# A change to a kernel

A Trainium2 kernel in raw Bass. Each change is traced through the code before it is run; then its result is given, and at the end why.

## The inputs

From the reference program:

~~~python
D_MODEL = 1024
BATCH = 1
SEQ = 256
DEPTH = 2
POOL_GROUPS = 4
POOL_GROUP_DIM = 64
POOL_WINDOWS = (2, 4, 8, 16)
D_POOL = POOL_GROUPS * POOL_GROUP_DIM
D_CONV = 256
CONV_WIDTH = 31
N_HEADS = 8
N_KV_HEADS = 2
HEAD_DIM = 64
D_ATTN = N_HEADS * HEAD_DIM
D_KV = N_KV_HEADS * HEAD_DIM
IDX_HEADS = 8
IDX_DIM = 64
TOPK_MAX = 256
Q_BLOCK = 128
ROPE_THETA = 10000.0
N_BRANCH = 3
IN_SIZES = (D_POOL, 2 * D_CONV, D_ATTN, D_KV, D_KV, IDX_HEADS * IDX_DIM, IDX_DIM, IDX_HEADS, N_BRANCH * D_MODEL)
D_IN = sum(IN_SIZES)
D_FF = 2816
FFN_CONV_WIDTH = 3
LN_EPS = 1e-5
DEEPNORM_ALPHA = (2 * DEPTH) ** 0.25
DEEPNORM_BETA = (8 * DEPTH) ** -0.25
DEPTH_2 = 4
GRID_W = 64
CTX_LEN = 256
N_MIXERS = 3
MIX_WIDTH = D_MODEL
A_HEADS = 16
A_KV_HEADS = 4
A_GROUP = A_HEADS // A_KV_HEADS
A_IN = A_HEADS * HEAD_DIM + 2 * A_KV_HEADS * HEAD_DIM + MIX_WIDTH
B_HEADS = MIX_WIDTH // HEAD_DIM
WIN_H = 8
WIN_W = 16
B_IN = 3 * B_HEADS * HEAD_DIM + MIX_WIDTH
C_V_DIM = 2 * HEAD_DIM
def setup_inputs(seed=0):
    out = dict(first_inputs(seed))
    for name, value in second_inputs(seed + 1).items():
        if name != "x":
            out[name + "_2"] = value
    return out
def setup_inputs(seed=0):
    import zlib
    import numpy as np
    out = dict(_drawn_inputs(seed))
    spreads = {}
    factors = {'b_in': 5.788,
     'conv_dw_b': 7.286,
     'conv_ln_g': 8.0,
     'conv_ln_b': 8.0,
     'ffn_dw_b': 6.487,
     'norm_g_2': 8.0,
     'ada_b_2': 7.906,
     'a_q_g_2': 8.0,
     'a_k_g_2': 8.0,
     'b_q_g_2': 8.0,
     'b_k_g_2': 8.0,
     'b_rpb_2': 8.0,
     'c_q_g_2': 8.0,
     'c_k_g_2': 8.0,
     'c_lam_q1_2': 64.0,
     'c_lam_k1_2': 64.0,
     'c_lam_q2_2': 7.067,
     'c_lam_k2_2': 8.0,
     'c_subln_g_2': 8.0}
    for name, (base, spread) in spreads.items():
        noise = np.random.default_rng([zlib.crc32(name.encode()), seed]).standard_normal(out[name].shape)
        drawn = base * np.exp(spread * noise) if base else spread * noise
        out[name] = __import__('jax').numpy.asarray(drawn.astype(out[name].dtype))
    for name, factor in factors.items():
        out[name] = (out[name] * factor).astype(out[name].dtype)
    return out
~~~

## The kernel

This version passes the check below. Parts that the changes do not touch are left out, as marked.

~~~python
from contextlib import ExitStack
import math
import concourse.bass as bass
import numpy as np
from concourse import mybir
P = 128
D = 1024
KC = D // P
T = 256
C = 256
N2 = T + C
DEPTH = 2
# ... lines 13 to 18 left out
FC = D_FF // P
NG = 3 * KC
TOPK = 64
ALPHA = (2 * DEPTH) ** 0.25
LN_EPS = 1e-5
EPS = 1e-6
NEG = -1e30
TAKEN = -3e38
KINDS = "ABCA"
# ... lines 28 to 48 left out
def const_layout():
    at, out = 0, {}
    def put(name, w):
        nonlocal at
# ... lines 53 to 59 left out
    for l in range(DEPTH):
# ... lines 61 to 67 left out
    for L in range(DEPTH2):
        put(f"qg{L}", 1); put(f"kg{L}", 1)
    put("lam", 4 * HD); put("subln", 1)
    return out, at
CL, NC_COLS = const_layout()
N_TILES = DEPTH * (5 + 1 + 4 + 2 + 5 + NG + KC + KC + 2 * FC + FC) + DEPTH2 * 24 + sum(
    2 * n_kv_chunks(k) + 3 * KC for k in KINDS)
def tile_plan():
    plan, at = "", {}
    def put(name, l, kinds):
        nonlocal plan
# ... lines 79 to 81 left out
    for l in range(DEPTH):
# ... lines 83 to 90 left out
    for L, kind in enumerate(KINDS):
# ... lines 92 to 102 left out
def build_program(nc, wall, consts, pos, x_in, ctx_in, nbias, y_out):
    F = mybir.dt.float32
# ... lines 105 to 109 left out
    with ExitStack() as stack:
# ... lines 111 to 144 left out
        half = arena[:, 15360:15360 + DEPTH * (4 + NG + 2)].rearrange("p (l n) -> p l n", l=DEPTH)
# ... lines 146 to 148 left out
        sq = sb("sq", [P, 4, N2])
        sq8 = sq[:, :, :].rearrange("p a (b t) -> p (a b) t", b=2)
# ... lines 151 to 158 left out
        pt = sb("pt", [P, 2, N2])
# ... lines 160 to 163 left out
        osb = scratch[:, 2 * N2:4 * N2].rearrange("p (a t n) -> p a t n", a=2, t=4)
# ... lines 165 to 181 left out
        yev = pt
# ... lines 183 to 185 left out
        NBm = small[:, 0:8]
        MX = small[:, 8:16]
        SUM = small[:, 16:24]
        RC = small[:, 24:32]
        RCL = small[:, 32:40]
        RQ = small[:, 40:56]
        RQP = small[:, 56:72]
        OSS = small[:, 72:76]; OSP = small[:, 76:80]; ORS = small[:, 80:84]
        M8 = small[:, 84:92]
        LAM = small[:, 92:100]
        PW = small[:, 100:116]
        EPC = small[:, 116:120]
        OSM = small[:, 124:128]
        GS = small[:, 120:121]
        gb = [psum(f"gemm{i}") for i in range(3)]
        sbk = [psum(f"score{i}") for i in range(2)]
        tb = psum("tbank")
        ob = psum("obank")
        st = psum("stat")
        def cc(name, i=0, n=1):
            o, _ = CL[name]
            return cst[:, o + i:o + i + n]
        def cw(name):
            o, w = CL[name]
            return cst[:, o:o + w]
        ident = cw("ident")
        names = """ss_used pads consts_in pos_in x_in ctx_in bias_in0 bias_in1 bias_in2 bias_in3 out_done
            hi_ready split_done h_hi_ready h_full h_ctx ada_gate gated_split bank_read act_step dve_step pool_step dve_setup pool_setup rope_args rope_tab c_tanh c_ready half_ready
            mean_ready centred squared var_ready sq_summed rstd_ready normed h_ready r_ready x2_ready x2_sq ada_evac ada_row ada_col
            raw_ready shuffled sin_mul roped raw_used vw_evac v1_ready
            conv_ab conv_in conv_done cmean conv_centred csq cvar crstd conv_n conv_t yconv_ready
            pool_in pool_mixed pool_mm ypool_ready
# ... lines 218 to 224 stand in the diff
        def lo_parts(eng, who, last, state):
            while state["lo"] <= min(last, N_TILES - 1):
                t = state["lo"]
                state["lo"] += 1
                if PLAN[t] == who:
                    q = int(SPLIT_NO[t])
                    eng.wait_ge(S["hi_ready"], q + 1)
                    eng.tensor_tensor(w_lo[:, q % SPLITS, :, :], ring[:, t % RING, :, :], w_hi[:, q % SPLITS, :, :].bitcast(F), ALU.subtract)\
                        .then_inc(slot_used[t % RING], 1)
        block = stack.enter_context(nc.Block())
        def units(kind, need_ctx):
            tiles = (0, 1, 2) if need_ctx else (0, 1)
            if kind == "C":
                return [(t, m) for t in tiles for m in range(2)]
            return [(t, hh) for hh in range(2) for t in tiles]
        def lag(kind):
            return 2 if kind == "C" else 1
        def turn_step(kind):
            return 4 if kind == "C" else 2
        def closes(kind, u):
            return kind != "C" or u[1] == 1
        def kbase(L):
            return sum(n_kv_chunks(KINDS[i]) for i in range(L))
        def vbase(L):
            return kbase(L)
        def rbase(L):
            return 10 * DEPTH + kbase(L) + KC * L
        def turned(R):
            return R - (kbase(2) - kbase(1) + KC if R >= rbase(2) else 0)
        def n_units(L):
# ... lines 255 to 260 stand in the diff
        def wait_scores_read(eng, s):
            if s < 0:
                return
            if s < 16 * DEPTH:
                l, i = s // 16, s % 16
                if i < 8:
                    eng.wait_ge(S["s_relu"], 8 * l + i + 1)
                else:
                    eng.wait_ge(S["exp_done"], 8 * l + i - 8 + 1)
            else:
                eng.wait_ge(S["exp_done"], s - 16 * DEPTH + 8 * DEPTH + 1)
        @block.sync
        def _(sp):
            sp.dma_start(r1[:, :, :], x_in).then_inc(S["x_in"], 16)
            sp.dma_start(cst[:, :], consts).then_inc(S["consts_in"], 16)
            sp.dma_start(posi, pos).then_inc(S["pos_in"], 16)
            for s in range(RING):
                sp.dma_start(ring[:, s, :, :], wall[s].rearrange("p (k n) -> p k n", k=KC)).then_inc(wslot[s], 16)
# ... lines 279 to 292 left out
        def _(pe):
# ... lines 294 to 358 left out
            def layer_norm(i):
# ... lines 360 to 375 left out
                if i < 2 * DEPTH:
                    n["h"] += 1
            def block1(l):
# ... lines 379 to 396 left out
                for i in range(NG):
# ... lines 398 to 424 left out
                    if 0 <= u - 1 < 8:
                        v = u - 1
                        s = l * 16 + 8 + v
                        pe.wait_ge(S["exp_done"], l * 8 + v + 1)
# ... lines 429 to 431 left out
                    if 0 <= u - 1 < 8:
                        v = u - 1
                        a = HD * (v % 2)
                        pe.wait_ge(S["t_read"], n["t"])
# ... lines 436 to 439 left out
                        pb = pt[:, v % 2, :]
# ... lines 441 to 502 left out
            def transpose_bank(src, blocks):
                if n["t"]:
                    pe.wait_ge(S["t_read"], n["t"])
                for j in range(blocks):
                    ins = pe.transpose(tb[:, j * P:(j + 1) * P], src(j), ident)
                ins.then_inc(S["t_ready"], 1)
                n["t"] += 1
            def block2(L):
                kind, need_ctx = KINDS[L], L < DEPTH2 - 1
                nk = n_kv_chunks(kind)
                NQ = N2 if need_ctx else T
                for m in range(KC):
                    pe.wait_ge(S["x2_sq"], L * KC + m + 1)
                    ins = pe.matmul(st[:, :], cw("ones_d"), sq[:, m % 4, :], start=(m == 0), stop=(m == KC - 1))
# ... lines 517 to 521 left out
                def ones_head(j):
# ... lines 523 to 525 left out
                    pe.matmul(st[:, :], cw("ones_head"), sq[:, j % 2, :], start=True, stop=True).then_inc(S["ss_ready"], 1)
# ... lines 527 to 542 left out
                def q_sums(c):
# ... lines 544 to 548 left out
                    for t in range(NQ // P):
                        ins = pe.matmul(st[:, 2 * t:2 * t + 2], sq[:, 2 + c % 2, t * P:(t + 1) * P], cw("ind_head"), start=True, stop=True)
# ... lines 551 to 555 left out
                us = units(kind, need_ctx)
                NU = len(us)
                def scores(c, u):
                    t, a = us[u][0], HD * us[u][1]
# ... lines 560 to 568 left out
                    else:
                        pe.matmul(bk[:, 0:C], q[:, 2 * P:3 * P], kT[a:a + HD, kc, T:N2], start=True, stop=True)
                        ins = pe.matmul(bk[:, C:2 * C], q[:, 3 * P:4 * P], kT[a:a + HD, kc, T:N2], start=True, stop=True)
# ... lines 572 to 574 left out
                def to_keys(c, u):
                    U = c * NU + u
                    if kind == "C":
                        pe.wait_ge(S["comb_ready"], (c * NU + u) // 2 + 1)
                    else:
                        pe.wait_ge(S["exp_done"], ebase(L) + U + 1)
                    src = eb[:, (U // 2) % 2, :] if kind == "C" else pr[:, U % 3, :]
                    transpose_bank(lambda j: src[:, j * P:(j + 1) * P], 4)
                    turned_at[c, u] = n["t"]
                def values(c, u):
                    t, hh = us[u]
                    g = (c * NU + u) // 2 if kind == "C" else c * NU + u
                    pe.wait_ge(S["t_read"], turned_at[c, u])
                    pe.wait_ge(S["o_read"], n["o"])
                    if c == 0 and (u < 2):
                        pe.wait_ge(S["v_ready"], vbase(L) + nk)
                    W = P if kind == "C" else HD
                    col = {"A": ((c // 4) * 2 + hh) * HD, "B": (2 * c + hh) * HD, "C": c * P}[kind]
                    pb = pt[:, g % 2, :]
# ... lines 594 to 603 left out
                def out_to_features(c):
                    pe.wait_ge(S["osb_ready"], L * KC + c + 1)
                    transpose_bank(lambda j: osb[:, c % 2, j, :], NQ // P)
                OT, lags = turn_step(kind), lag(kind)
                past = [None] * 4
                for c in range(KC):
# ... lines 610 to 618 left out
                    spot, parts = 0, NU if kind == "C" else 2 * NU
                    def gemm_part():
                        nonlocal spot
# ... lines 622 to 624 left out
                    for u in range(NU):
                        scores(c, u)
                        gemm_part()
                        past = [(c, u)] + past[:3]
                        if past[lags] and closes(kind, us[past[lags][1]]):
                            to_keys(*past[lags])
                        if kind != "C":
                            gemm_part()
                        if past[lags + 1] and closes(kind, us[past[lags + 1][1]]):
                            values(*past[lags + 1])
                        if u == OT and c:
                            out_to_features(c - 1)
                        if u == NU - 2 and c + 1 < KC:
                            q_sums(c + 1)
                last = [(KC - 1, u) for u in range(NU) if closes(kind, us[u])]
# ... lines 640 to 661 left out
            for l in range(DEPTH):
# ... lines 663 to 667 left out
        def _(act):
            n = dict(tile=0, g=0, step=0, ada=0, row=0, hi=0)
            def seq(ins):
                n["step"] += 1
                ins.then_inc(S["act_step"], 1)
                act.wait_ge(S["act_step"], n["step"])
# ... lines 674 to 684 left out
            def hi_parts(last):
                while n["hi"] <= min(last, N_TILES - 1):
                    t = n["hi"]
                    n["hi"] += 1
                    if PLAN[t] != "R":
# ... lines 690 to 693 left out
                        act.activation(w_hi[:, q % SPLITS, :, :], ring[:, t % RING, :, :], ACT.Copy).then_inc(S["hi_ready"], 1)
            def ada_row_out():
                b = op(4)
                seq(act.activation(ada_rows[0:2, n["row"] % 2, :], b[0:2, :], ACT.Copy))
                act.sem_inc(S["bank_read"], 1)
                act.sem_inc(S["ada_row"], 1)
                n["row"] += 1
            def ada_columns_out():
# ... lines 702 to 705 left out
                seq(act.activation(ada[:, :, :, :].rearrange("p l m v -> p (l m v)")[:, r * 8:(r + 1) * 8], b[:, 0:8], ACT.Copy))
                act.sem_inc(S["bank_read"], 1)
                act.sem_inc(S["ada_evac"], 1)
# ... lines 709 to 715 left out
            def layer_norm(i, b_name):
                for m in range(KC):
                    act.wait_ge(S["centred"], i * KC + m + 1)
                    act.activation(sq8[:, m, :], d1[:, m, :], ACT.Square).then_inc(S["squared"], 1)
# ... lines 720 to 722 left out
                seq(act.activation(rstd[:, 0:T], lnv[:, 0:T], ACT.Exp, scale=-0.5))
                act.activation(zh[:, 0, 0:T], rstd[:, 0:T], ACT.Square).then_inc(S["rstd_ready"], 1)
                fill(FILL[i] - 1)
                for m in range(KC):
                    act.wait_ge(S["normed"], i * KC + m + 1)
                    if i < 2 * DEPTH:
# ... lines 729 to 731 left out
            def block1(l):
                def plain(name, j, k):
# ... lines 734 to 739 left out
                    act.sem_inc(S["bank_read"], 1)
# ... lines 741 to 744 left out
                seq(act.activation(pt[:, 0, 0:272], b[:, 0:272], ACT.Copy))
                act.sem_inc(S["bank_read"], 1)
                act.sem_inc(S["vw_evac"], 1)
                for j in range(2):
                    b = op()
                    seq(act.activation(zt[:, j, 0:T], b[:, 0:T], ACT.Identity, bias=half[:, l, 2 * j:2 * j + 1], scale=0.5))
                    act.sem_inc(S["bank_read"], 1)
                    b = op()
                    seq(act.activation(zt[:, j, T:2 * T], b[:, 0:T], ACT.Tanh, bias=half[:, l, 2 * j + 1:2 * j + 2], scale=0.5))
                    act.sem_inc(S["bank_read"], 1)
                    act.sem_inc(S["conv_ab"], 1)
                for j in range(2):
                    b = op()
                    seq(act.activation(upool[:, j, 16:16 + T], b[:, 0:T], ACT.Identity, bias=cc(f"b_pool{l}", j)))
                    act.sem_inc(S["bank_read"], 1)
                act.sem_inc(S["pool_in"], 1)
# ... lines 761 to 763 left out
                for i in range(NG):
# ... lines 765 to 772 left out
                    if 0 <= u < 8:
                        U = 8 * l + u
                        act.wait_ge(S["s_max"], U + 1)
                        for t, (a, z) in enumerate(((0, P), (P, 3 * P))):
                            ins = act.activation(pr[:, u % 3, a:z], e1[:, u % 2, a:z], ACT.Exp, bias=NBm[:, 2 * (u % 4) + t:2 * (u % 4) + t + 1],
                                                 accum_out=SUM[:, 2 * (u % 4) + t:2 * (u % 4) + t + 1])
                        ins.then_inc(S["exp_done"], 1)
                    b = op()
                    act.activation(gates[:, i, :], b[:, 0:T], ACT.Tanh, bias=half[:, l, 4 + i:5 + i], scale=0.5)\
                        .then_inc(S["bank_read"], 1)
                    if i == 8:
                        act.wait_ge(S["pool_mm"], l + 1)
                        for j in range(2):
                            ins = act.activation(ypool[:, j, :], ob[:, j * T:(j + 1) * T], ACT.Copy, scale=cc(f"pool_s{l}", j))
                        ins.then_inc(S["ypool_ready"], 1)
                    if i == 9:
                        act.wait_ge(S["conv_centred"], l + 1)
                        for j in range(2):
                            ins = act.activation(sq8[:, j, :], cacc[:, j, :], ACT.Square)
                        ins.then_inc(S["csq"], 1)
                    if i == 10:
                        act.wait_ge(S["cvar"], l + 1)
                        seq(act.activation(lnv[:, 0:T], st[:, T:2 * T], ACT.Ln, bias=EPC[:, 0:1]))
                        seq(act.activation(rstd[:, 0:T], lnv[:, 0:T], ACT.Exp, scale=-0.5))
                        act.activation(zh[:, 0, 0:T], rstd[:, 0:T], ACT.Square).then_inc(S["crstd"], 1)
                    if i == 21:
                        act.wait_ge(S["conv_n"], l + 1)
                        for j in range(2):
                            act.activation(zt[:, j, 0:T], cacc[:, j, :], ACT.Tanh, bias=half[:, l, 4 + NG + j:5 + NG + j], scale=0.5)
                            ins = act.activation(zt[:, j, T:2 * T], cacc[:, j, :], ACT.Identity, bias=half[:, l, 4 + NG + j:5 + NG + j], scale=0.5)
                        ins.then_inc(S["conv_t"], 1)
                for m in range(KC):
# ... lines 805 to 808 left out
                    act.activation(yev[:, m % 2, :], b[:, :], ACT.Copy, scale=0.5).then_inc(S["bank_read"], 1)
                    n["g"] += 1
                    b = gb[(n["g"] - 1) % 3]
                    seq(act.activation(mev[:, m % 2, 0:T], b[:, 0:T], ACT.Copy, scale=0.5))
                    act.sem_inc(S["bank_read"], 1)
                    act.sem_inc(S["y_evac"], 1)
# ... lines 815 to 818 left out
                for j in range(FC):
                    J = l * FC + j
                    for v in range(2):
# ... lines 822 to 825 left out
                        act.activation(fst[:, e, :], b[:, 0:T], ACT.Identity, bias=cc(f"ffn_b{l}", v * FC + j),
                                       scale=cc(f"ffn_w{l}", 3 * (v * FC + j) + 2)).then_inc(S["ff_evac"], 1)
# ... lines 828 to 834 left out
            def ff_tanh(J):
# ... lines 836 to 838 left out
                act.activation(sbk[J % 2][:, 0:T], fst[:, 2 * (J % 3), :], ACT.Tanh, scale=0.5).then_inc(S["ff_tanh"], 1)
            def residual_chunk(l, which, m, tiles):
# ... lines 841 to 844 left out
                seq(act.activation(pt[:, m % 2, 0:T], b[:, 0:T], ACT.Copy))
                act.sem_inc(S["bank_read"], 1)
                act.sem_inc(S["mix_evac"], 1)
            def block2(L):
                kind, need_ctx = KINDS[L], L < DEPTH2 - 1
                nk = n_kv_chunks(kind)
                NQ = N2 if need_ctx else T
                us = units(kind, need_ctx)
                NU = len(us)
                act.preload_act_table_set("natural_log_exp_and_others")
                for m in range(KC):
# ... lines 856 to 862 left out
                    act.activation(sq[:, m % 4, :], x2[:, m, :], ACT.Square).then_inc(S["x2_sq"], 1)
                act.wait_ge(S["sq_summed"], (L + 1) * KC)
                seq(act.activation(lnv, st[:, :], ACT.Ln, bias=EPC[:, 1:2]))
                seq(act.activation(rstd[:, :], lnv, ACT.Exp, scale=-0.5))
                act.activation(zh[:, 0, :], rstd[:, :], ACT.Square).then_inc(S["rstd_ready"], 1)
                for m in range(KC):
                    act.wait_ge(S["normed"], (5 + L) * KC + m + 1)
                    act.activation(h2[:, m, 0:T], h2[:, m, 0:T], ACT.Identity, bias=ada[:, L, m, 0:1], scale=mod[:, m, 0:1])\
# ... lines 871 to 874 left out
                for m in range(KC):
                    act.wait_ge(S["h_ctx"], L * KC + m + 1)
                    act.activation(h_hi[:, m, :], h2[:, m, :], ACT.Copy).then_inc(S["h_hi_ready"], 1)
                def evac_qk(R, dst_sq, gain, signal, N):
                    b = op()
                    seq(act.activation(dst_sq, b[:, 0:N], ACT.Square))
                    if R >= 2:
                        act.wait_ge(S["raw_used"], R - 1)
                    act.activation(raw[:, R % 2, 0:N], b[:, 0:N], ACT.Identity, scale=gain).then_inc(S["raw_ready"], 1)
                    act.wait_ge(S["raw_ready"], R + 1)
                    act.sem_inc(S["bank_read"], 1)
                    act.sem_inc(signal, 1)
                def rk(j):
                    J = kbase(L) + j
                    act.wait_ge(S["ss_ready"], J + 1)
                    seq(act.activation(lnv, st[:, :], ACT.Ln, bias=EPC[:, 1:2], scale=1.0 / HD))
                    if J >= 2:
                        act.wait_ge(S["roped"], rbase(L) + j - 1 if j >= 2 else rbase(L))
                    seq(act.activation(zt[:, j % 2, :], lnv, ACT.Exp, scale=-0.5))
                    act.activation(zh[:, j % 2, :], zt[:, j % 2, :], ACT.Square).then_inc(S["rk_ready"], 1)
                for j in range(nk):
                    b = op()
                    seq(act.activation(vv[:, :, j * P:(j + 1) * P], b[:, :].rearrange("p (t n) -> p t n", t=4), ACT.Copy))
                    act.sem_inc(S["bank_read"], 1)
                    act.sem_inc(S["v_ready"], 1)
                    if j == 0:
                        for _ in range(FILL_RMS[L]):
                            ada_columns_out()
                for j in range(nk):
                    evac_qk(rbase(L) + j, sq[:, j % 2, :], cc(f"kg{L}"), S["k_sq"], N2)
                    if j:
                        rk(j - 1)
                def evac_q(c):
                    evac_qk(rbase(L) + nk + c, sq[:, 2 + c % 2, 0:NQ], cc(f"qg{L}"), S["q_sq"], NQ)
                def evac_z(c):
                    b = op()
                    Z = L * KC + c
                    if Z >= 2:
                        act.wait_ge(S["zs_ready"], Z - 1)
                    act.activation(zt[:, c % 2, 0:NQ], b[:, 0:NQ], ACT.Tanh, scale=0.5)
# ... lines 915 to 920 stand in the diff
                evac_z(0)
                for c in range(KC):
                    for u in range(NU):
                        if u == 0 and c:
                            evac_z(c)
                        U = ebase(L) + c * NU + u
                        i4 = U % 4
                        t, hh = us[u]
                        s = U - 8 * DEPTH + 16 * DEPTH
                        act.wait_ge(S["s_max"], U + 1)
                        dst = pr[:, (c * NU + u) % 3, :]
                        if kind == "C" and c * NU + u >= 3:
                            act.wait_ge(S["comb_ready"], (c * NU + u - 3) // 2 + 1)
                        if kind == "B" and t < 2:
                            ins = act.activation(dst, eb[:, U % 2, :], ACT.Exp, bias=NBm[:, 2 * i4:2 * i4 + 1], accum_out=SUM[:, 2 * i4:2 * i4 + 1])
                        else:
                            src = sbk[s % 2]
                            for q in range(1 if t < 2 else 2):
                                rq = RQ[:, 8 * (c % 2) + 2 * (t + q) + hh:8 * (c % 2) + 2 * (t + q) + hh + 1]
                                a, z = (0, N2) if t < 2 else (q * C, (q + 1) * C)
# ... lines 941 to 952 stand in the diff
                    M = L * KC + m
                    if M >= 2:
                        act.wait_ge(S["x2_ready"], M - 1)
                    if need_ctx:
                        act.activation(rot[:, m % 2, T:N2], b[:, T:N2], ACT.Copy, scale=ada[:, L, 16 + m, 1:2])
                    seq(act.activation(rot[:, m % 2, 0:T], b[:, 0:T], ACT.Copy, scale=ada[:, L, 16 + m, 0:1]))
                    act.sem_inc(S["bank_read"], 1)
                    act.sem_inc(S["yo_evac"], 1)
            act.wait_ge(S["rope_args"], 1)
            act.activation(cos1, d1[:, 0, :], ACT.Sin)
            act.activation(sin1, d1[:, 1, :], ACT.Sin).then_inc(S["rope_tab"], 1)
            act.wait_ge(S["lam_sum"], 1)
            act.activation(LAM[:, 2:4], LAM[:, 0:2], ACT.Exp).then_inc(S["lam_exp"], 1)
            act.activation(th_c[:, :], cw("c"), ACT.Tanh, scale=0.5).then_inc(S["c_tanh"], 1)
            layer_norm(0, "ln_in_b")
            for l in range(DEPTH):
                block1(l)
# ... lines 970 to 972 left out
        def _(dve):
# ... lines 974 to 976 left out
            def seq(ins):
                n["step"] += 1
                ins.then_inc(S["dve_step"], 1)
                dve.wait_ge(S["dve_step"], n["step"])
            def refine(y, y2, mean_sq, scale, eps, read=None):
                x = zs[:, 0, 0:y.shape[1]]
                ins = dve.tensor_scalar(x, mean_sq, scale, eps, ALU.mult, ALU.add)
                seq(ins)
                if read:
                    dve.sem_inc(S[read], 1)
# ... lines 987 to 1007 left out
            def rope_start(R, N, cos, dst):
# ... lines 1009 to 1013 left out
                dve.sem_inc(S["raw_used"], 1)
            def rope_end(R, N, dst, scale=None):
                dve.wait_ge(S["sin_mul"], turned(R) + 1)
                ins = dve.tensor_tensor(dst, dst, rot[:, R % 2, 0:N], ALU.add)
                if scale is not None:
                    seq(ins)
                    ins = dve.tensor_tensor(dst, dst, scale, ALU.mult)
# ... lines 1021 to 1024 left out
            def block1(l):
# ... lines 1026 to 1044 left out
                for i in range(NG):
# ... lines 1046 to 1086 left out
                    if 0 <= u < 8:
                        U = 8 * l + u
                        j2 = 2 * (u % 4)
                        dve.wait_ge(S["s_ready"], 16 * l + 8 + u + 1)
                        for t, (a, z) in enumerate(((0, P), (P, 3 * P))):
                            ins = dve.tensor_tensor_reduce(e1[:, u % 2, a:z], sbk[u % 2][:, a:z], amask[:, a:z], HD ** -0.5, TAKEN,
                                                           ALU.add, ALU.max, MX[:, j2 + t:j2 + t + 1])
# ... lines 1094 to 1096 left out
                        dve.tensor_scalar(NBm[:, j2:j2 + 2], MX[:, j2:j2 + 2], -1.0, None, ALU.mult).then_inc(S["s_max"], 1)
                    if 0 <= u - 1 < 8:
                        v = u - 1
                        j2 = 2 * (v % 4)
                        dve.wait_ge(S["exp_done"], 8 * l + v + 1)
                        seq(dve.reciprocal(RC[:, j2:j2 + 2], SUM[:, j2:j2 + 2]))
                        dve.wait_ge(S["t_ready"], n["t"] + 1)
                        dve.tensor_copy(pt[:, v % 2, 0:384], tb[:, 0:384]).then_inc(S["t_read"], 1)
# ... lines 1105 to 1107 left out
                        for t in range(2):
                            ins = dve.tensor_scalar(o1[:, t, h:h + HD], ob[:, t * HD:(t + 1) * HD], RC[:, j2 + t:j2 + t + 1], None, ALU.mult)
# ... lines 1110 to 1124 left out
                for half_ in range(2):
                    dve.wait_ge(S["t_ready"], n["t"] + 1)
                    seq(dve.tensor_copy(oT1[:, 2 * half_:2 * half_ + 2, :], tb[:, :].rearrange("p (c t) -> p c t", c=2)))
                    dve.sem_inc(S["t_read"], 1)
                    n["t"] += 1
                dve.sem_inc(S["oT_ready"], 1)
# ... lines 1131 to 1144 left out
                for j in range(FC):
                    J = l * FC + j
                    for v in range(2):
# ... lines 1148 to 1154 left out
                        dve.sem_inc(S["bank_read"], 1)
                        if v == 0:
                            dve.sem_inc(S["ff_conv"], 1)
# ... lines 1158 to 1162 left out
                layer_norm(2 + 2 * l, f"ln2_g{l}", f"ln2_b{l}" if l < DEPTH - 1 else None)
# ... lines 1164 to 1172 left out
            def residual(l, which, m):
# ... lines 1174 to 1177 left out
                dve.scalar_tensor_tensor(r1[:, m, :], x2[:, m, 0:T], ALPHA, pt[:, m % 2, 0:T], ALU.mult, ALU.add).then_inc(S["r_ready"], 1)
            def block2(L):
                kind, need_ctx = KINDS[L], L < DEPTH2 - 1
                nk = n_kv_chunks(kind)
                NQ = N2 if need_ctx else T
                us = units(kind, need_ctx)
                NU = len(us)
# ... lines 1185 to 1192 left out
                refine(rstd[:, :], zh[:, 0, :], st[:, :], 1.0, EPS)
# ... lines 1194 to 1203 left out
                def plain_qk(R, N, dst, scale=None):
                    dve.wait_ge(S["raw_ready"], R + 1)
                    if scale is None:
                        ins = dve.tensor_copy(dst, raw[:, R % 2, 0:N])
                    else:
                        ins = dve.tensor_tensor(dst, raw[:, R % 2, 0:N], scale, ALU.mult)
                    seq(ins)
                    dve.sem_inc(S["roped"], 1)
                    dve.sem_inc(S["raw_used"], 1)
                for j in range(nk):
# ... lines 1214 to 1217 left out
                    refine(zt[:, j % 2, :], zh[:, j % 2, :], st[:, :], 1.0 / HD, EPS, "ss_used")
# ... lines 1219 to 1231 left out
                def q_rms(c):
                    a = 8 * (c % 2)
                    dve.wait_ge(S["qss_ready"], L * KC + c + 1)
                    dve.tensor_scalar(RQP[:, a:a + NQ // HD], st[:, 0:NQ // HD], HD * EPS, None, ALU.add).then_inc(S["qss_read"], 1)
                def biggest(c, u):
                    U = ebase(L) + c * NU + u
                    s = U + 8 * DEPTH
                    i2 = 2 * (U % 4)
                    t, hh = us[u]
                    bk = sbk[s % 2]
                    dve.wait_ge(S["s_ready"], s + 1)
                    if u == 0:
                        dve.wait_ge(S["rq_ready"], L * KC + c + 1)
                    rqc = lambda t_: RQ[:, 8 * (c % 2) + 2 * t_ + hh:8 * (c % 2) + 2 * t_ + hh + 1]
                    if kind == "B" and t < 2:
                        head = 2 * c + hh
                        if t == 0:
                            dve.wait_ge(S[f"bias_in{head % 4}"], 16 * (head // 4 + 1))
                        e = eb[:, U % 2, :]
                        dve.scalar_tensor_tensor(e[:, 0:T], bk[:, 0:T], rqc(t), nb_sb[:, head % 4, t * T:(t + 1) * T], ALU.mult, ALU.add)
                        seq(dve.tensor_scalar(e[:, T:N2], bk[:, T:N2], rqc(t), None, ALU.mult))
                        if t == 1:
                            dve.sem_inc(S["nb_used"], 1)
                        dve.tensor_reduce(NBm[:, i2:i2 + 1], e, AX, ALU.max, negate=True).then_inc(S["s_max"], 1)
# ... lines 1256 to 1263 stand in the diff
                    i2 = 2 * (U % 4)
                    w = 1 if t < 2 else 2
                    j2 = 2 * ((U - 1) % 4)
                    dve.wait_ge(S["exp_done"], U + 1)
                    seq(dve.reciprocal(RC[:, i2:i2 + w], SUM[:, i2:i2 + w]))
                    seq(dve.reciprocal(RC[:, j2:j2 + w], SUM[:, j2:j2 + w]))
                    seq(dve.tensor_scalar(RCL[:, i2:i2 + w], RC[:, i2:i2 + w], LAM[:, 5:6], None, ALU.mult))
                    g = c * NU + u
                    p0, p1 = pr[:, (g - 1) % 3, :], pr[:, g % 3, :]
                    both = eb[:, (g // 2) % 2, :]
                    for q in range(w):
                        a, z = (0, N2) if w == 1 else (q * C, (q + 1) * C)
                        seq(dve.tensor_scalar(both[:, a:z], p0[:, a:z], RC[:, j2 + q:j2 + q + 1], None, ALU.mult))
                        ins = dve.scalar_tensor_tensor(both[:, a:z], p1[:, a:z], RCL[:, i2 + q:i2 + q + 1], both[:, a:z], ALU.mult, ALU.add)
                        if q < w - 1:
                            seq(ins)
                    ins.then_inc(S["comb_ready"], 1)
                def group(c, u):
                    U = ebase(L) + c * NU + u
                    i2 = 2 * (U % 4)
# ... lines 1284 to 1293 stand in the diff
                def output(c, u):
                    U = ebase(L) + c * NU + u
                    t, hh = us[u]
                    i2 = 2 * (U % 4)
                    w = 1 if t < 2 else 2
                    dve.wait_ge(S["o_ready"], n["o"] + 1)
                    n["o"] += 1
                    W = P if kind == "C" else HD
                    for q in range(w):
                        tile_ = t + q
                        if kind == "C":
                            dst = osb[:, c % 2, tile_, :]
                            ins = dve.tensor_copy(dst, ob[:, q * W:(q + 1) * W])
                        else:
                            dst = osb[:, c % 2, tile_, hh * HD:(hh + 1) * HD]
                            ins = dve.tensor_scalar(dst, ob[:, q * W:(q + 1) * W], RC[:, i2 + q:i2 + q + 1], None, ALU.mult)
                        if q < w - 1:
                            seq(ins)
# ... lines 1312 to 1339 stand in the diff
                    dve.wait_ge(S["zs_ready"], L * KC + c + 1)
                    seq(dve.tensor_tensor(gated[:, place(c), 0:NQ], tb[:, 0:NQ], zs[:, c % 2, 0:NQ], ALU.mult))
                    dve.sem_inc(S["t_read"], 1)
                    dve.sem_inc(S["gated_ready"], 1)
                def place(c):
                    return (c + nk) % KC
                def split_gated(c):
                    x = gated[:, place(c), 0:NQ]
                    seq(dve.tensor_copy(h_hi[:, c, 0:NQ], x))
                    dve.tensor_tensor(h_lo[:, c, 0:NQ], x, h_hi[:, c, 0:NQ].bitcast(F), ALU.subtract).then_inc(S["gated_split"], 1)
                q_start(0)
                q_end(0)
                q_rms(0)
                OT, lags = turn_step(kind), lag(kind)
                past = [None] * 4
                n_split = 0
                for c in range(KC):
                    for u in range(NU):
                        biggest(c, u)
                        if u == NU - 1 and c + 1 < KC:
                            q_end(c + 1)
                        past = [(c, u)] + past[:3]
                        if kind == "C" and past[1] and closes(kind, us[past[1][1]]):
                            combine(*past[1])
                        if past[lags] and closes(kind, us[past[lags][1]]):
# ... lines 1365 to 1372 stand in the diff
                            q_start(c + 1)
                        if u == NU - 1 and c + 1 < KC:
                            q_rms(c + 1)
                        if c == KC - 1:
                            while n_split < min(2 * u + 2, KC - 1 if u >= OT else KC - 2):
                                split_gated(n_split)
                                n_split += 1
                last = [(KC - 1, u) for u in range(NU) if closes(kind, us[u])]
                if kind == "C":
                    combine(*last[-1])
# ... lines 1383 to 1390 stand in the diff
                    dve.wait_ge(S["yo_evac"], L * KC + m + 1)
                    dve.tensor_tensor(x2[:, m, 0:NQ], x2[:, m, 0:NQ], rot[:, m % 2, 0:NQ], ALU.add).then_inc(S["x2_ready"], 1)
            dve.memset(small[:, :], 0.0).then_inc(S["dve_setup"], 1)
            dve.wait_ge(S["dve_setup"], 1)
            seq(dve.memset(PW, -0.5))
            seq(dve.memset(EPC[:, 0:1], LN_EPS))
            seq(dve.memset(EPC[:, 1:2], EPS))
            dve.wait_ge(S["consts_in"], 16)
            dve.wait_ge(S["pos_in"], 16)
            f0, f1, f2 = d1[:, 2, :], d1[:, 3, :], d1[:, 4, :]
            seq(dve.tensor_copy(f0, posi))
            seq(dve.tensor_scalar(f0, f0, cc("inv_freq"), None, ALU.mult))
            two_pi = 2 * math.pi
            c1 = 6.28125
            c2 = float(np.float32(np.round((two_pi - c1) * 2 ** 20) / 2 ** 20))
            c3 = two_pi - c1 - c2
            for dst, off in ((d1[:, 0, :], 0.25), (d1[:, 1, :], 0.0)):
                seq(dve.tensor_scalar(f1, f0, 1 / two_pi, off, ALU.mult, ALU.add))
# ... lines 1409 to 1416 left out
            dve.sem_inc(S["rope_args"], 1)
            for l in range(DEPTH):
# ... lines 1419 to 1423 left out
            dve.sem_inc(S["lam_sum"], 1)
            seq(dve.tensor_scalar(GS, cc("subln"), 0.5 * (1 - LAMBDA_INIT), None, ALU.mult))
            dve.wait_ge(S["lam_exp"], 1)
# ... lines 1427 to 1434 left out
            dve.sem_inc(S["dve_setup"], 1)
            layer_norm(0, "ln_in_g", "ln_in_b")
            for l in range(DEPTH):
# ... lines 1438 to 1441 left out
        def _(pool):
            n = dict(step=0, lo=0)
            def seq(ins):
                n["step"] += 1
                ins.then_inc(S["pool_step"], 1)
                pool.wait_ge(S["pool_step"], n["step"])
# ... lines 1448 to 1489 left out
            def block1(l):
# ... lines 1491 to 1494 left out
                seq(pool.tensor_tensor(v1, pt[:, 0, 0:272], cw(f"vwi_b{l}"), ALU.add))
# ... lines 1496 to 1518 left out
            def block2(L):
                kind, need_ctx = KINDS[L], L < DEPTH2 - 1
                nk = n_kv_chunks(kind)
                NQ = N2 if need_ctx else T
                us = units(kind, need_ctx)
                NU = len(us)
                def load_bias(head):
                    if head >= 4:
                        pool.wait_ge(S["nb_used"], head - 3)
# ... lines 1528 to 1544 left out
                def q_pow(c):
# ... lines 1546 to 1548 left out
                    pool.tensor_tensor(RQ[:, a:a + w], RQP[:, a:a + w], PW[:, 0:w], ALU.pow).then_inc(S["rq_ready"], 1)
# ... lines 1550 to 1556 left out
                q_side(0)
                q_pow(0)
                for c in range(KC):
                    split_to(AT["qz", L] + 2 * c + 1 + AHEAD)
                    if kind == "C" and c:
                        subln_pow(c - 1)
                    z_side(c)
                    if kind == "B":
                        for head in (2 * c + 4, 2 * c + 5):
                            if head < 16:
                                load_bias(head)
                    if c + 1 < KC:
                        q_side(c + 1)
                        q_pow(c + 1)
                split_to(AT["w_out", L] + 1)
                if kind == "C":
                    subln_pow(KC - 1)
                for m in range(KC):
# ... lines 1575 to 1581 stand in the diff
                block1(l)
            for L in range(DEPTH2):
                block2(L)
def w_tile(w):
    out = np.zeros((P, KC, P), w.dtype)
    k = w.shape[0] // P
    out[:, :k, :w.shape[1]] = w.reshape(k, P, -1).transpose(1, 0, 2)
    return out.reshape(P, KC * P)
def chunks(v):
    return v.reshape(-1, P).T
def pack_weights(a):
    tiles = []
    ada = [a["ada_w_2"][L][:, m * P:(m + 1) * P] for L in range(DEPTH2) for m in range(24)]
    def fill(n):
        for _ in range(n):
            tiles.append(w_tile(ada.pop(0)))
    fill(4 * FILL[0])
    q1 = head_cols(PAIRS1, ROPE_ORDER)
    two = np.concatenate([ROPE_ORDER, HD + ROPE_ORDER])
    for l in range(DEPTH):
# ... lines 1602 to 1631 left out
    seen = {"A": 0, "B": 0, "C": 0}
    for L, kind in enumerate(KINDS):
# ... lines 1634 to 1652 left out
def axial_tables():
    t = np.arange(T)
    inv = (10000.0 ** (-np.arange(16, dtype=np.float32) / 16)).astype(np.float32)
    ang = {0: (t // GRID_W).astype(np.float32)[:, None] * inv, 1: (t % GRID_W).astype(np.float32)[:, None] * inv}
    cos, sin = np.ones((P, N2), np.float32), np.zeros((P, N2), np.float32)
# ... lines 1658 to 1663 left out
def pack_consts(a):
    out = np.zeros((P, NC_COLS), np.float32)
# ... lines 1666 to 1682 left out
    inv = (10000.0 ** (-np.arange(32, dtype=np.float32) / 32)).astype(np.float32)
# ... lines 1684 to 1692 left out
    for l in range(DEPTH):
# ... lines 1694 to 1704 left out
        bd = np.zeros((P, 2, P), np.float32)
# ... lines 1706 to 1714 left out
    seen = {"A": 0, "B": 0, "C": 0}
    for L, kind in enumerate(KINDS):
# ... lines 1717 to 1721 left out
    put("subln", a["c_subln_g_2"][0].reshape(P, 1))
    return out
def pack_neighbour_bias(rpb):
# ... lines 1725 to 1730 left out
    b = np.where(inside[None], rpb[:, d_row, d_col], np.float32(NEG))
# ... lines 1732 to 1734 left out
def kernel(**inputs):
# ... lines 1736 to 1748 left out
    out = nc.dram_tensor("y_t", (P, KC, T), mybir.dt.float32, kind="ExternalOutput").ap()
# ... lines 1750 to 1753 left out
~~~

## The check

Each version is built for the chip and then run in the instruction-level simulator with its race detector on. The run must end, and the outputs must be finite and agree with the reference within bounds. A version can fail by a data race, a semaphore race, a deadlock, NaN or inf, wrong values, a read of memory that it has not written, or a refusal by the build. The simulator fills memory that was never written with NaN and refuses most reads of bytes that still belong to an earlier tile.

## Change 1, to the kernel above

~~~diff
--- before.py
+++ after.py
@@ -218,7 +218,7 @@
             s_ready s_relu relu_used score_ready s_max exp_done t_ready t_read o_ready o_read oT_ready
             y_evac y_gated merged_ready mix_evac mix_used ff_evac ff_conv ff_tanh ff_ready
             k_sq ss_ready rk_ready q_sq qss_ready qss_read rq_ready z_evac zs_ready gated_ready comb_ready
-            oss_ready ors_ready osb_ready nb_used v_ready k_used lam_sum lam_exp gs_ready yo_evac yo_used st_read""".split()
+            oss_ready ors_ready osb_ready osb_full nb_used v_ready k_used lam_sum lam_exp gs_ready yo_evac yo_used st_read""".split()
         S = {n: sem(n) for n in names}
         wslot = [sem(f"wslot{i}") for i in range(RING)]
         slot_used = [sem(f"slot_used{i}") for i in range(RING)]
@@ -255,6 +255,8 @@
             return KC * len(units(KINDS[L], L < DEPTH2 - 1))
         def ebase(L):
             return 8 * DEPTH + sum(n_units(i) for i in range(L))
+        def tbase(L):
+            return 10 * DEPTH + sum(n_units(i) // (2 if KINDS[i] == "C" else 1) + KC for i in range(L))
         def up_bank(l, i):
             before = 2 * FILL[0] + l * (17 + NG + 2 * KC + KC + 2 * FILL[1] + 2 * FC + KC + 2 * FILL[2])
             return (before + 17 + NG + 2 * KC + KC + 2 * FILL[1 + 2 * l] + i) % 3
@@ -915,6 +917,26 @@
                     seq(act.activation(zh[:, c % 2, 0:NQ], b[:, 0:NQ], ACT.Copy, scale=GS if kind == "C" else 0.5))
                     act.sem_inc(S["bank_read"], 1)
                     act.sem_inc(S["z_evac"], 1)
+                turned_n = tbase(L)
+                def keys(c, u):
+                    nonlocal turned_n
+                    turned_n += 1
+                    act.wait_ge(S["t_ready"], turned_n)
+                    act.activation(pt[:, (c * NU + u) // 2 % 2, :], tb[:, :], ACT.Copy).then_inc(S["t_read"], 1)
+                def output_squares(c):
+                    act.wait_ge(S["osb_full"], c + 1)
+                    for t in range(4):
+                        ins = act.activation(sq[:, 1, t * P:(t + 1) * P], osb[:, c % 2, t, :], ACT.Square, scale=2.0 ** -32, accum_out=OSS[:, t:t + 1])
+                    ins.then_inc(S["oss_ready"], 1)
+                def subln(c):
+                    nonlocal turned_n
+                    turned_n += 1
+                    act.wait_ge(S["ors_ready"], c + 1)
+                    for t in range(4):
+                        ins = act.activation(osb[:, c % 2, t, :], osb[:, c % 2, t, :], ACT.Copy, scale=ORS[:, t:t + 1])
+                    ins.then_inc(S["osb_ready"], 1)
+                OT, lags = turn_step(kind), lag(kind)
+                past = [None] * 4
                 evac_q(0)
                 rk(nk - 1)
                 act.wait_ge(S["roped"], rbase(L) + nk)
@@ -941,12 +963,24 @@
                                 ins = act.activation(dst[:, a:z], src[:, a:z], ACT.Exp, scale=rq, bias=NBm[:, 2 * i4 + q:2 * i4 + q + 1],
                                                      accum_out=SUM[:, 2 * i4 + q:2 * i4 + q + 1])
                         ins.then_inc(S["exp_done"], 1)
+                        if kind == "C":
+                            past = [(c, u)] + past[:3]
+                            if past[lags] and closes(kind, us[past[lags][1]]):
+                                keys(*past[lags])
+                            if past[lags + 1] and past[lags + 1][1] == NU - 1:
+                                output_squares(past[lags + 1][0])
+                            if u == OT - 1 and c:
+                                subln(c - 1)
                         if u == NU // 2 and c + 1 < KC:
                             evac_q(c + 1)
                         if c == KC - 1 and FILL_SLOT[L] and u in ((NU // 2, NU - 1) if FILL_SLOT[L] == 2 else (NU - 1,)):
                             ada_row_out()
                 for _ in range(FILL_SLOT[L]):
                     ada_columns_out()
+                if kind == "C":
+                    keys(KC - 1, NU - 1)
+                    output_squares(KC - 1)
+                    subln(KC - 1)
                 act.wait_ge(S["ada_gate"], 2 * (L + 1))
                 for m in range(KC):
                     b = op()
@@ -1256,8 +1290,9 @@
                         return
                     w = 1 if t < 2 else 2
                     seq(dve.tensor_reduce(MX[:, i2:i2 + w], bk[:, :] if t < 2 else bk[:, :].rearrange("p (a n) -> p a n", a=2), AX, ALU.max))
-                    rq = RQ[:, 8 * (c % 2) + 2 * t + hh:8 * (c % 2) + 2 * t + hh + 2 * w - 1:2]
-                    dve.scalar_tensor_tensor(NBm[:, i2:i2 + w], MX[:, i2:i2 + w], -1.0, rq, ALU.mult, ALU.mult).then_inc(S["s_max"], 1)
+                    for q in range(w):
+                        ins = dve.tensor_scalar(NBm[:, i2 + q:i2 + q + 1], MX[:, i2 + q:i2 + q + 1], rqc(t + q), -1.0, ALU.mult, ALU.mult)
+                    ins.then_inc(S["s_max"], 1)
                 def combine(c, u):
                     U = ebase(L) + c * NU + u
                     t, hh = us[u]
@@ -1284,10 +1319,10 @@
                     w = 1 if us[u][0] < 2 else 2
                     g = c * NU + u
                     if kind == "C":
-                        g //= 2
-                    else:
-                        dve.wait_ge(S["exp_done"], U + 1)
-                        seq(dve.reciprocal(RC[:, i2:i2 + w], SUM[:, i2:i2 + w]))
+                        n["t"] += 1
+                        return
+                    dve.wait_ge(S["exp_done"], U + 1)
+                    seq(dve.reciprocal(RC[:, i2:i2 + w], SUM[:, i2:i2 + w]))
                     dve.wait_ge(S["t_ready"], n["t"] + 1)
                     dve.tensor_copy(pt[:, g % 2, :], tb[:, :]).then_inc(S["t_read"], 1)
                     n["t"] += 1
@@ -1312,28 +1347,7 @@
                     ins.then_inc(S["o_read"], 1)
                     dve.wait_ge(S["o_read"], n["o"])
                     if u == NU - 1:
-                        if kind == "C":
-                            output_squares(c)
-                        else:
-                            dve.sem_inc(S["osb_ready"], 1)
-                def output_squares(c):
-                    o_sc = sq[:, 0, :]
-                    seq(dve.tensor_scalar(o_sc, osb[:, c % 2, :, :].rearrange("p t n -> p (t n)"), 2.0 ** -32, 1e18, ALU.mult, ALU.min))
-                    seq(dve.tensor_scalar(o_sc, o_sc, -1e18, None, ALU.max))
-                    for t in range(4):
-                        src = o_sc[:, t * P:(t + 1) * P]
-                        seq(dve.tensor_tensor_reduce(sq[:, 1, 0:P], src, src, 1.0, 0.0, ALU.mult, ALU.add, OSS[:, t:t + 1]))
-                    seq(dve.tensor_scalar(OSM, OSS, 2.0 ** 64, None, ALU.is_lt))
-                    seq(dve.tensor_scalar(OSP, OSS, 2.0 ** 64, 2.0 ** 64 / P, ALU.min, ALU.mult))
-                    dve.tensor_scalar(OSP, OSP, EPS, None, ALU.add).then_inc(S["oss_ready"], 1)
-                def subln(c):
-                    dve.wait_ge(S["ors_ready"], c + 1)
-                    seq(dve.tensor_tensor(ORS, ORS, OSM, ALU.mult))
-                    for t in range(4):
-                        ins = dve.tensor_scalar(osb[:, c % 2, t, :], osb[:, c % 2, t, :], ORS[:, t:t + 1], None, ALU.mult)
-                        if t < 3:
-                            seq(ins)
-                    ins.then_inc(S["osb_ready"], 1)
+                        dve.sem_inc(S["osb_full" if kind == "C" else "osb_ready"], 1)
                 def gate_out(c):
                     dve.wait_ge(S["t_ready"], n["t"] + 1)
                     n["t"] += 1
@@ -1365,8 +1379,6 @@
                             group(*past[lags])
                         if past[lags + 1] and closes(kind, us[past[lags + 1][1]]):
                             output(*past[lags + 1])
-                        if u == OT - 1 and c and kind == "C":
-                            subln(c - 1)
                         if u == OT and c:
                             gate_out(c - 1)
                         if u == NU - 2 and c + 1 < KC:
@@ -1383,8 +1395,6 @@
                 group(*last[-1])
                 output(*last[-2])
                 output(*last[-1])
-                if kind == "C":
-                    subln(KC - 1)
                 gate_out(KC - 1)
                 split_gated(KC - 1)
                 for m in range(KC):
@@ -1575,7 +1585,11 @@
                     split_to(AT["w_out", L] + m + AHEAD)
             def subln_pow(c):
                 pool.wait_ge(S["oss_ready"], c + 1)
-                pool.tensor_tensor(ORS[:, :], OSP[:, :], PW[:, 0:4], ALU.pow).then_inc(S["ors_ready"], 1)
+                seq(pool.tensor_scalar(OSP, OSS, 2.0 ** 64, 2.0 ** 64 / P, ALU.min, ALU.mult))
+                seq(pool.tensor_scalar(OSP, OSP, EPS, None, ALU.add))
+                seq(pool.tensor_tensor(ORS[:, :], OSP[:, :], PW[:, 0:4], ALU.pow))
+                seq(pool.tensor_scalar(OSM, OSS, 2.0 ** 64, None, ALU.is_lt))
+                pool.tensor_tensor(ORS, ORS, OSM, ALU.mult).then_inc(S["ors_ready"], 1)
             pool.wait_ge(S["consts_in"], 16)
             pool.wait_ge(S["dve_setup"], 2)
             for l in range(DEPTH):
~~~

### Trace

1. Hunks in order.
 - Names: adds the semaphore `osb_full`.
 - `tbase(L)`: counts transposes before block2 layer L.
 - ACT block2: adds `turned_n`, `keys` (reads `tb`, writes `pt`, increments `t_read`), `output_squares` (reads `osb`, writes `sq[:, 1]` and `OSS`, increments `oss_ready`), `subln` (rewrites `osb` by `ORS`, increments `osb_ready`), and `OT, lags, past`.
 - ACT unit loop and tail: calls to these for kind C.
 - DVE `biggest`: `NBm` from `tensor_scalar` with `rqc(t + q)` as scalar, instead of a strided tensor.
 - DVE `group`: for C only counts `n["t"]`.
 - DVE `output`: increments `osb_full` (C) or `osb_ready`. DVE `output_squares` and `subln` are removed with their calls.
 - Pool `subln_pow`: takes over clamp, mean, eps, mask.

2. `tbase` against the transposes. In block1, `group`-like turns number 8 per layer (u = 0..7), plus 2 in `for half_ in range(2)`, so 10 per layer; `10 * DEPTH` = 20. In block2 a non-C layer turns once per unit plus KC for `out_to_features`. Layers 0 (A) and 1 (B) have 3 tiles x 2 = 6 units per c, so 48 + 8 = 56 each. C is L = 2 with `need_ctx` true: 6 units, 3 closing per c, 24 + 8. `tbase(2)` = 20 + 56 + 56 = 132. The expression `n_units(i) // 2` only matters past C, where no `keys` runs. PE's other calls of `transpose_bank` are in omitted lines, but `ada` columns use a gemm bank (`b[:, 0:8]`, with `bank_read`), and DVE's n["t"] in block1 shows only 8 + 2. It agrees.

3. PE order for C. us = (0,0),(0,1),(1,0),(1,1),(2,0),(2,1); `closes` at u = 1, 3, 5. lag = 2, OT = 4. At c, u: after scores, `past[2]` is u - 2. Closing u - 2: at u = 3 (key 1), u = 5 (key 3), and next c u = 1 (key 5 of c - 1). Values at `past[3]`: u = 4 (1), next c u = 0 (3), next c u = 2 (5). `out_to_features(c-1)` at u = 4. So for c = 1: turns are key(0,5) at u=1, key(1,1) at u=3, out(0) at u=4, key(1,3) at u=5. In sequence from the base: key(0,1)=133, key(0,3)=134, key(0,5)=135, key(1,1)=136, out(0)=137, key(1,3)=138.

4. ACT `turned_n` in the same order. `keys` at u=3 -> 133, u=5 -> 134, c=1 u=1 -> 135, u=3 -> `keys(1,1)` then `subln(0)` because `u == OT - 1` = 3. `keys` first: 136; `subln` then increments to 137, standing for the out(0) turn. u=5: `keys(1,3)` -> 138. It matches. Tail: `past` ends at (7,5); turned (7,5) remains, then PE's last `out_to_features(7)`. `keys(7, 5)` and then `subln`. For c=7: u=1 key(6,5), u=3 key(7,1), subln(6), u=5 key(7,3), tail key(7,5). All 24 keys.

5. `t_read` increments. Two engines now increment it: ACT by `keys`, DVE by `gate_out`. Does a wait meet on wrong increments? PE waits `t_read >= n["t"]` before each turn, so turn k+1 starts only after all k reads; reads alternate strictly with turns. `values` waits for `turned_at`. With t_ready = 137, DVE waits in `gate_out` for `n["t"] + 1`; `group` counts `n["t"]` by one per closing unit. DVE order at u=3: group(c,1); u=4: output(c,1), then gate_out(c-1); u=5: group(c,3). n["t"] before gate_out(0): 132 + 4 (133,134,135,136) = 136, wait for 137. Correct.

6. Semaphore race on `t_read`: could the ACT increment for 136 and the DVE increment for 137 be concurrent? Turn 137 waits `t_read` >= 136, which needs ACT's copy completed; DVE's read waits for `t_ready` 137. Ordered. ACT's 138 follows t_ready 138, after PE's wait on 137. Closed by `pe.wait_ge(S["t_read"], n["t"])`.

7. `pt` slot. PE's `values` takes `g = (c*NU+u)//2`, `pb = pt[:, g % 2, :]`; ACT writes `pt[:, (c * NU + u) // 2 % 2, :]`; precedence gives ((..)//2)%2. Same slot. WAR: key g+2 overwrites what values(g) read. PE order: values(0,1) at u=4, key(0,5) turn at c=1 u=1, values(0,3) at c=1 u=0. The t_ready of turn g+2 is issued by PE after values(g) in program order; the Trainium skill's TensorE page states that matmuls start and complete in program order, so t_ready (g+2) implies values(g) ended. First `keys` of the layer against layer 1's last users of `pt` (as PE values) is ordered the same way by t_ready 133. `yev = pt` is block1 only. ACT writes pt from layer 1's DVE writes: PE's waits chained. Next, layer 3's DVE writes of `pt` after ACT's in C: t_ready again after values on PE. Closed.

8. DVE's own knowledge: `output` reads `ob` after `o_ready`. `combine` writes `both = eb[:, (g//2)%2]`, read by PE's turn; formerly DVE itself waited `t_ready` in `group`, so that the overwriting of `eb` two groups later was ordered. Now `group` returns without waiting. What orders combine(g+2) after PE's turn of group g? DVE's order: at u, biggest, combine(past[1] closing), i.e. u=2: combine(1); u=4: combine(3); next u=0: combine(5). combine(0,5) at c=1, u=0 writes slot 0, which turn(0,1) read. Before it DVE did output(0,1) at c=0, u=4, waiting `o_ready`, issued by values(0,1) after turn 133. So eb slot 0 is free. combine(1,1) at c=1,u=2 writes slot of group 1 (g index 3): turn(0,3) was at u=5; output(0,3) runs at c=1 u=0 with an `o_ready` wait. Ordered before u=2. combine(1,3) (group 4, slot 0) at c=1,u=4: output(0,5) at c=1,u=2. Ordered. Tail: after u=5 of c=7, combine(7,5) overwrites group (7,1)'s slot; output(7,1) was at u=4. Closed by `dve.wait_ge(S["o_ready"], n["o"] + 1)`.

9. `pr` ring of three: ACT writes `pr[(c*NU+u)%3]` after `comb_ready`; unchanged. Deadlock check: ACT at unit 3 in c=0 waits `comb_ready >= 0//2+1 = 1` as before, then `keys(0,1)` after its exp 3. `keys` needs t_ready 133: PE after scores(0,3) turns (0,1) on `comb_ready` 1, given by DVE at u=2 after biggest(0,2). PE scores(0,3) needs the exp of unit 1 read. ACT has exp 3 issued. No cycle. PE scores(0,4) needs exp 2. ACT unit 4 needs s_max 5 and comb_ready (4-3)//2+1 = 1. Fine.

10. ACT `output_squares(c)` at `past[3][1] == 5`: next c, u = 2, waits `osb_full >= c+1`. DVE gives it in output(c,5) at c+1, u=2, after biggest(c+1,2) and combine(c+1,1). combine(c+1,1) waits exp_done of u=1; ACT has passed it. output needs o_ready from values(c,5), on PE at c+1, u=2 after scores(c+1,2). `values` needs turn (c,5) read by ACT at c+1,u=1. PE's scores(c+1,2) needs exp of (c+1,0). gemm_part's banks: PE may emit gemms there whose evacuations lie on ACT: `evac_z(c+1)` at u=0 and `evac_q(c+2)` at u=3. PE at u=0..2 writes gemm groups: parts = 6 per c, spread; q(c+1) and z(c+1) within a c presumably, three banks. A gemm that fills in c+1 by u=2 waits for a bank three gemms back, which ACT evacuated earlier. Their exact schedule is in lines 610-624, left out; evac_z's wait for its gemm at (c+1, u=0) needs PE to have emitted z(c+1) by the previous c, in the passing code too, and evac_q(c+2) at u=3 comes after the new waits at u=1, 2, 3 for PE progress to the turn at u=3 only. PE progress past scores(c+1,3) to the turn needs no ACT step beyond u=3's exp except gemm banks. No cycle visible.

11. `subln(c-1)` on ACT at u=3 waits `ors_ready`; Pool gives it in `subln_pow(c - 1)`, called after `split_to(...)` in iteration c, before `z_side(c)`. Does Pool's z_side(c-1), q_side(c), q_pow(c) or split_to need something ACT does later? q_pow(c) feeds biggest(c,0), already passed. `split_to(AT["qz", L] + 2*c + 1 + AHEAD)` depends on `hi_ready`, from ACT `hi_parts` in `op()`, called at evac_z(c) (u=0), before u=3. It also depends on ring slots loaded. Whether hi_parts reaches AT+2c+1+AHEAD by evac_z(c) is in lines left out (674-684). Previously DVE's subln(c-1) at u=3 waited on the same Pool step, and DVE blocked there would not run biggest(c,4), so ACT would stop at exp 4, having already run `evac_q(c+1)` at u=3 (`u == NU // 2`). Now ACT blocks at subln before `evac_q(c+1)`, which stands after the new block. So could Pool's `split_to` need a tile whose hi part is emitted in evac_q(c+1)'s `op()`? This is the sharp question.

12. The count: Q and Z tiles alternate: q(0), z(0), q(1), z(1)... with `AT["qz"]` at q(0). evac_z(c) handles tile AT+2c+1, and `split_to(AT + 2c + 1 + AHEAD)` names precisely the tile of z(c) plus AHEAD, so it matches the hi parts released through tile z(c)'s `op`, if `op` calls hi_parts(tile + AHEAD). evac_q(c+1) would be tile AT+2c+2. The numbers of the `split_to` argument line up with evac_z(c), done at u=0 before the wait. The remaining need is that ring slots for those tiles be loaded; ACT's own hi part waited for the same load. `z_side(c)` comes after `subln_pow`. Closed as far as the printed lines reach.

13. First-order tail: Pool `subln_pow(7)` after `split_to(AT["w_out"] + 1)`. In the tail ACT runs ada columns, keys(7,5), output_squares(7), subln(7), before the w_out `op()` calls. If split_to(w_out + 1) requires hi parts only released in the w_out op's, ACT waits on `ors_ready` for ever. Tiles: z(7) = AT+15; w_out's first tile is then the next after q/z, plus fills (`ada` tiles are of "FILL_SLOT"). `op` at evac_z(7) releases up to AT+15+AHEAD; the row-out ops release more. AHEAD and the fills' places decide. Formerly DVE, not ACT, waited on this Pool step; but ACT would next wait `ada_gate` and `op()`, whose hi_parts may precede its bank wait. If split_to(w_out+1) lies within AHEAD, it is fine: `w_out` is at z(7)+1 or after the fills, so w_out+1 is z(7)+2 or two past the last fill tile, needing AHEAD >= 2, and fill ops run before the tail. `split_to(AT["w_out", L] + m + AHEAD)` in the m loop suggests AHEAD is the lookahead of `op`, and +1 a safe bound, but the value is left out.

14. `osb` accesses. ACT squares read `osb[:, c%2]` after osb_full; subln rewrites in place on ACT. Within ACT, subln's read of ORS follows `ors_ready`. Same-engine: squares read osb and subln writes it later, after ors_ready, itself after oss_ready at squares' completion (the last instruction carries it; ACT is strict FIFO per the TensorE page of the Trainium skill). PE's out turn waits `osb_ready >= L*KC + c + 1` = 17 + c. Total before C: DVE gave 16. ACT gives 8 in C, then DVE in layer 3. Ordered. Next writer osb[c%2] is output(c+2,1): after gate_out(c), after t_ready of out(c). Closed.

15. `osb_full` is waited at c+1 and counted only in C, one layer. `oss_ready` and `ors_ready` likewise. DVE's `output` does `dve.wait_ge(S["o_read"], n["o"])` before `sem_inc`, so all osb pieces are complete: w=2 pieces, q=0 by `seq`, last by o_read. Earlier units likewise.

16. Aliasing of `sq`: ACT writes `sq[:, 1, t*P..]`. In C, `sq[:, 2 + c%2]` holds q squares; `sq[:, 0:2]` held k squares, read by PE's `ones_head`. Last k, j = nk-1, whose ss_ready ACT waited in `rk(nk - 1)` before. So sq[:,1] is free. After C, layer 3 writes sq by ACT itself, in order; x2_sq to PE. Four squares write disjoint columns; squares of c+1 overwrite c's, dead, on the same in-order engine. A WAW without a wait on one engine: the second set is issued after ors_ready(c), so after completion. `osb` lies in `scratch[:, 2*N2:4*N2]`; its aliases were live before.

17. OSS write against Pool's read: squares(c+1) come after `ors_ready(c)`, whose increment is on Pool's last instruction, after OSS's last read (`OSM` op, seq'd). Pool's ORS write for c+1 follows oss_ready(c+1), which ACT issues after subln(c) in order; does subln(c)'s read of ORS finish? ACT is strict FIFO, and oss_ready fires at completion of a later instruction. In addition, `OSM = small[:, 124:128]`, `GS = 120:121`, no overlap. ORS, 80:84; Pool's partitions are all the same core, and `seq` waits separate its steps.

18. accum_out semantics: does an accumulation into `OSS` start at zero? `SUM` uses the same form, written once per unit and used as a sum, so it restarts. Values: scale 2^-32, squares; old code clamped at 1e18 before squaring (1e36 x 128 = 1.3e38, finite). Without the clamp, osb above about 2^32 x 1.8e19 is needed for inf: unreachable except for infinite osb. `min(OSS, 2^64)*2^64/P + EPS`: same as before. If OSS underflowed? (o*2^-32)^2 for o = 1 is 5e-20, times 2^64/128 restores o^2/128. Range fine.

19. Legality. `act.activation(pt, tb, ACT.Copy)` reads 512 fp32 PSUM columns: legal. It needs no table switch; Square and Copy are fillers. `pt` precision: Copy preserves fp32. `scale=ORS[:, t:t+1]` on Copy: the code already uses `ACT.Copy, scale=cc(...)`. `scale=2.0**-32` on Square is an immediate. `nbm`: `tensor_scalar(NBm, MX, rqc, -1.0, mult, mult)` gives -MX*rq, the same product. rqc(t+q) indexes 8*(c%2)+2*(t+q)+hh, same as the old strided slice with step 2. For C t=2, w=2: columns for tiles 2 and 3. Two writes, disjoint columns, last one signals; DVE's completion in order. Pool `ALU.is_lt`, `min`, `pow`: on SBUF only; `pow` was already Pool's, while `min` and `is_lt` on Pool's tensor_scalar are not shown refused by any page.

20. Does NBm read MX without waiting? `seq(dve.tensor_reduce(...))` precedes. PSUM collision: ACT reads `tb` while PE writes `tb`? `t_ready`/`t_read` gate it. DVE `gate_out` reads `tb` after its own t_ready. ACT `exp` reading sbk and DVE `biggest` are unchanged.

21. `SUM`/`RC` and ACT run-ahead: DVE formerly bounded by group's wait; ACT's SUM write to i4 four units later waits s_max U+1, from biggest(U), after combine of U-4's pair (combine(u-1) runs at u+1). For U-4 and U-3: combine at U-2. Closed. PE `sbk` reuse waits exp_done, unchanged. `NBm` at i2 for U+4: biggest(U+4) waits s_ready, which PE issues after exp_done(U+2). Closed.

22. `st` bank: `q_sums(c+1)` at u = 4 on PE needs q_sq(c+1) from evac_q(c+1) at ACT u=3, now after subln(c-1). PE at u=4 does `out_to_features(c-1)` first, needing osb_ready from subln: given before evac_q. PE's q_sums then waits evac_q: no reverse wait, as evac_q's gemm must be issued in PE parts by u=3, and its `raw_used` wait needs DVE q_start(c-1) (for c = 0 the last k), long done. DVE q_start(c+1) at u=4 follows gate_out. No cycle.

23. Weighing. The counts, slots and eb reuse close; `seq` on ACT uses `act_step`, untouched. The riskiest new access is ACT's write of `pt` and the loss of DVE's `t_ready` wait before `eb` reuse, closed by the `o_ready` wait in `output`. What stays open is the tail's `ors_ready` wait against `split_to(AT["w_out", L] + 1)`, decided by left-out constants; a deadlock is the leading alternative. The forecast is a pass.

Verdict before the run: it passes the check (chance of passing: 75 in 100).

### Result

The version passed the check. It also gave the right result on a Trainium2 chip.

## Why change 1 passed

A near version produced NaN or inf:

~~~text
NonfiniteError: dt.float32@scratch_set+1024:[[2048, 128], [1, 128]]_acted has 16384 nonfinite elements, 100%
~~~

From that version to this one:

~~~diff
--- before.py
+++ after.py
@@ -927,5 +927,5 @@
                     act.wait_ge(S["osb_full"], c + 1)
                     for t in range(4):
-                        ins = act.activation(sq[:, 1, t * P:(t + 1) * P], osb[:, c % 2, t, :], ACT.Square, accum_out=OSS[:, t:t + 1])
+                        ins = act.activation(sq[:, 1, t * P:(t + 1) * P], osb[:, c % 2, t, :], ACT.Square, scale=2.0 ** -32, accum_out=OSS[:, t:t + 1])
                     ins.then_inc(S["oss_ready"], 1)
                 def subln(c):
@@ -1585,10 +1585,9 @@
                     split_to(AT["w_out", L] + m + AHEAD)
             def subln_pow(c):
-                big = float(np.finfo(np.float32).max)
                 pool.wait_ge(S["oss_ready"], c + 1)
-                seq(pool.tensor_scalar(OSP, OSS, big, 1.0 / P, ALU.min, ALU.mult))
+                seq(pool.tensor_scalar(OSP, OSS, 2.0 ** 64, 2.0 ** 64 / P, ALU.min, ALU.mult))
                 seq(pool.tensor_scalar(OSP, OSP, EPS, None, ALU.add))
                 seq(pool.tensor_tensor(ORS[:, :], OSP[:, :], PW[:, 0:4], ALU.pow))
-                seq(pool.tensor_scalar(OSM, OSS, big, None, ALU.is_le))
+                seq(pool.tensor_scalar(OSM, OSS, 2.0 ** 64, None, ALU.is_lt))
                 pool.tensor_tensor(ORS, ORS, OSM, ALU.mult).then_inc(S["ors_ready"], 1)
             pool.wait_ge(S["consts_in"], 16)
~~~

The most fragile place is the range of the subln squares. `output_squares` squares `osb` straight away, while the removed DVE code first multiplied by `2.0 ** -32` and clamped to ±1e18. What keeps it right is `ACT.Square, scale=2.0 ** -32`.

The near version lacks that scale. Its message names offset 1024 of `scratch`. 2*N2 = 1024 is where `osb` starts, so this is `osb[:, 0, 0, :]`, 128 x 128 = 16384 elements; `_acted` is most likely the result of the activation on it. An unscaled fp32 square overflows above about 1.8e19, so every element there was at least that large. The likely source is LAM, an exponential of inputs scaled up to 64-fold.

With the scale, a square overflows only above about 7.9e28. Pool undoes it with `2.0 ** 64 / P`, and `is_lt` against 2^64 zeroes ORS where the unscaled sum would reach 2^128.

The near version's `big` clamp and mask come after the square, too late for the simulator's nonfinite check. Its final output and its behaviour on a chip are not shown; by the code, an infinite OSS would give ORS = 0. The deciding rule comes from the message and fp32 range, not from a skill page.

The trace in hindsight. Step 18 decided it: it weighed the scale and the lost clamp. One claim there goes too far: "unreachable except for infinite osb". A finite |osb| above about 7.9e28 also makes the square infinite, and a row sum overflows sooner. The near run shows values of at least 1.8e19, so the margin was real; step 23 ranked `pt` and `eb` riskier.

Step 19's "Square and Copy are fillers" goes beyond the skill page, which names copy but not square among fillers.

Step 17's "Pool's partitions are all the same core" is false: by the GPSIMD page of the skill, core k owns partitions 16k to 16k+15, so these operands span eight cores. The conclusion stands, because each core reads back only partitions it wrote and `seq` waits between the steps. In step 21, "combine(u-1) runs at u+1" is off by one: `combine(*past[1])` runs unit u-1 at u, which is what gives the step's own "combine at U-2".

Steps 10, 11 and 13 rested on left-out lines (`gemm_part`, AHEAD, `op`). The pass settles that no deadlock comes from `ors_ready` or `split_to`. The recounts hold: `tbase(2)` = 132, `gate_out(0)` waits for 137, and the `o_ready` wait protects `eb`.

To carry over. When a fused activation replaces a scale-and-clamp before a square, check the largest finite input against fp32 range at the square itself, since a later clamp does not stop a nonfinite check on the intermediate.
